# State-space and attention mixer with residual, then grouped top-two expert routing

A Trainium2 kernel in raw Bass, and a series of changes to it. Each change is traced through the code, then its result is given.

The kernel gives each engine its own program inside one block, and the programs meet only through semaphores. The sync engine streams weights through `ring` and later through the expert slots in `eslot`; TensorE multiplies into eight PSUM banks, each with a `full` and a `free` count; ScalarE and VectorE read the banks out. A state-space branch with sine and cosine tables and scans, and an attention branch over chunks of 64 tokens, are merged in `mg`, projected and added into `xr`. Routing then writes per-expert records to DRAM, and GpSimd reads them into `lst`, gathers up to 128 rows per expert into `xe`, and scatters the results from `oe` to `yrow`. The expert steps are software pipelined over 32 experts with SBUF buffers reused every two or four experts, and `overflow` runs further passes when the `most` count exceeds 128.

## The inputs

The reference program's inputs, by name, type and shape:

~~~text
x: float32 [1, 512, 1024]
g_mix: float32 [1, 1024]
w_in: float32 [1, 1024, 3328]
q_norm: float32 [1, 64]
k_norm: float32 [1, 64]
ssm_lambda_re: float32 [1, 32, 64]
ssm_lambda_im: float32 [1, 32, 64]
ssm_log_step: float32 [1, 32]
ssm_b_re: float32 [1, 32, 64, 16]
ssm_b_im: float32 [1, 32, 64, 16]
ssm_c_re: float32 [1, 32, 16, 64]
ssm_c_im: float32 [1, 32, 16, 64]
ssm_d: float32 [1, 32, 16]
ssm_w_glu: float32 [1, 512, 512]
ssm_b_glu: float32 [1, 512]
attn_sinks: float32 [1, 8]
w_ssm_proj: float32 [1, 512, 1024]
w_attn_proj: float32 [1, 512, 1024]
w_out: float32 [1, 1024, 1024]
g_ffn: float32 [1, 1024]
w_group_router: float32 [1, 1024, 4]
b_group_router: float32 [1, 4]
w_expert_router: float32 [1, 4, 1024, 8]
b_expert_router: float32 [1, 4, 8]
w_expert_gate: float32 [1, 4, 8, 1024, 256]
w_expert_up: float32 [1, 4, 8, 1024, 256]
w_expert_down: float32 [1, 4, 8, 256, 1024]
~~~

## The kernel

This version passes the check below. Parts that the changes do not touch are left out, as marked.

~~~python
from contextlib import ExitStack
import numpy as np
import concourse.bass as bass
from concourse import mybir
F32 = mybir.dt.float32
I32 = mybir.dt.int32
ALU = mybir.AluOpType
ACT = mybir.ActivationFunctionType
AX = mybir.AxisListType
P = 128
D = 1024
KD = D // P
T = 512
TT = T // P
CH = 512
NG, SG, NS = 32, 16, 64
ST = NG * NS // P
NH, HD = 8, 64
NKV = 2
PAIRS = NH // 2
QKV = NH * HD + 2 * NKV * HD
CHUNK = 64
NC = T // CHUNK
W_IN = CH + QKV + 2 * D
COLS = 256
BLOCK = KD * COLS
RING = 4
NGRP, EPG = 4, 8
NE = NGRP * EPG
DE = 256
SLOTS = 4
NR = NGRP + NE
EPS = 1e-6
MAGIC = 12582912.0
TWO_PI = 6.283185
NONE = 4096
LN2_HI, LN2_LO = 0.693359375, -2.12194440e-4
C_ID, C_TRI, C_ONE = 0, 128, 256
C_T = 384
C_ROPE = C_T + T
C_GL = C_ROPE + TT * 32
C_I4 = C_GL + 4
C_I8 = C_I4 + NGRP
C_E = C_I8 + EPG
C_REC = C_E + NE
C_Q = C_REC + TT * 8
C_N = C_Q + 1
# ... lines 48 to 71 left out
class Order:
    def __init__(self, eng, sem):
        self.eng, self.sem, self.n = eng, sem, 0
    def mark(self, ins):
        self.n += 1
        ins.then_inc(self.sem, 1)
        return self.n
    def wait(self, n=None):
        self.eng.wait_ge(self.sem, self.n if n is None else n)
    def link(self, ins):
        self.mark(ins)
        self.wait()
class Banks:
    def __init__(self):
        self.used = [0] * 8
        self.of = {}
        self.turn = 0
    def take(self, key, bank=None):
        if bank is None:
            bank = 5 + self.turn % 3
            self.turn += 1
        self.of[key] = (bank, self.used[bank])
        self.used[bank] += 1
def slot_work(t):
    if t < 4:
        return [("qkv", 3 * t + i) for i in range(3)]
    return [("gate", t - 4)]
def plan_banks():
# ... lines 100 to 119 left out
    for tt in range(TT):
        b.take(("qT", tt))
        b.take(("kT", tt))
    for c in range(NC):
        b.take(("score", c), c % 2)
# ... lines 125 to 143 left out
def weight_blocks():
    blocks = [("in", c) for c in range(W_IN // COLS)]
    blocks += [("glu", 0), ("ssm", 0), ("att", 0), ("ssm", 1), ("att", 1)]
    return blocks + [("out", c) for c in range(D // COLS)]
def last_use(kind, c):
    if kind == "in":
        return ("u", 2 * c + 1) if c < 2 else ("qkv", 4 * c - 5) if c < 5 else ("gate", 2 * c - 9)
    return ("o", TT - 1, 1) if kind == "out" else ("glu", 3) if kind == "glu" else (kind, 4 * c + 3)
def build(nc, x, g_mix, w_in, q_norm, k_norm, lam_re, lam_im, log_step, b_re, b_im, c_re, c_im,
          ssm_d, w_glu, b_glu, sinks, w_ssm, w_att, w_out, g_ffn, w_rg, b_rg, w_re, b_er,
          w_eg, w_eu, w_ed, consts, out):
    banks = plan_banks()
# ... lines 156 to 158 left out
    with ExitStack() as ctx:
        def sb(name, shape, dt=F32):
            return ctx.enter_context(nc.sbuf_tensor(name, [P, *shape], dt))
        def sem(name):
            return ctx.enter_context(nc.semaphore(name))
        pb = [ctx.enter_context(nc.psum_tensor(f"bank{i}", [P, 512], F32)) for i in range(8)]
        cst = sb("cst", [C_N])
        xr = sb("xr", [TT, D])
        hT = sb("hT", [KD, T])
        xs = sb("xs", [2, D])
        cw = xs[:, 0, :].rearrange("p (q r m) -> p q r m", q=4, r=2)
        ring = sb("ring", [RING, BLOCK])
        gates = sb("gates", [2 * KD, T])
        slot0 = sb("slot0", [3 * BLOCK])
        slot1 = sb("slot1", [3 * BLOCK])
        slot2 = sb("slot2", [3 * BLOCK])
        qT = sb("qT", [PAIRS, T])
        kT = sb("kT", [NKV, CHUNK + T])
        v_mid = sb("v_mid", [NC // 2 - 1, NKV * HD])
        par = sb("par", [40, ST])
        g1 = sb("g1", [KD])
        g2 = sb("g2", [KD])
        dsk = sb("dsk", [4])
        bgl = sb("bgl", [4])
        qkn = sb("qkn", [2, HD])
        snk = sb("snk", [PAIRS])
        wr = sb("wr", [KD, NR])
        brt = sb("brt", [NR])
        small = sb("small", [64])
        soft = sb("soft", [2, 8, PAIRS])
        nrm = sb("nrm", [4, NH + NKV])
        bgh = sb("bgh", [4])
        none = sb("none", [512], I32)
        rc = sb("rc", [SLOTS, 4], I32)
        idx = sb("idx", [TT, 2], I32)
        most = sb("most", [1], I32)
        ident = cst[:, C_ID:C_ID + P]
        tri = cst[:, C_TRI:C_TRI + P]
        ones = cst[:, C_ONE:C_ONE + P]
        tpos = cst[:, C_T:C_T + T]
        s5 = slot0[:, :].rearrange("p (n t) -> p n t", t=T)
        turn, rot = s5[:, 0], s5[:, 1]
        sin_t = [s5[:, 2], s5[:, 3]]
        cos_t = [s5[:, 4], s5[:, 5]]
        pr = [s5[:, 6 + n] for n in range(4)]
        st_re, st_im = s5[:, 10], s5[:, 11]
        raw_b = [slot0[:, 256 * n:256 * n + 256].rearrange("p (t h) -> p t h", h=SG) for n in range(2)]
        raw_c = [slot0[:, 512 + 256 * n:768 + 256 * n].rearrange("p (q s) -> p q s", s=NS) for n in range(2)]
        blk_b = [slot0[:, 1024 + 512 * n:1536 + 512 * n].rearrange("p (t g h) -> p t g h", g=2, h=SG)
                 for n in range(2)]
        blk_c = [slot0[:, 2048 + 512 * n:2560 + 512 * n].rearrange("p (q g s) -> p q g s", g=2, s=NS)
                 for n in range(2)]
        tmp_b = [slot0[:, 3072 + 256 * n:3328 + 256 * n].rearrange("p (t h) -> p t h", h=SG) for n in range(4)]
        qkv = slot1[:, 0:TT * QKV].rearrange("p (t c) -> p t c", c=QKV)
        kdup = slot1[:, 3072:4096].rearrange("p (t v r d) -> p t v r d", v=NKV, r=2, d=HD)
        prob = [slot1[:, 3072 + 512 * n:3584 + 512 * n].rearrange("p (h k) -> p h k", k=P) for n in range(2)]
        prT = [slot1[:, 4096 + 512 * n:4608 + 512 * n].rearrange("p (h k) -> p h k", k=P) for n in range(2)]
        sqk = slot1[:, 4096:4096 + 640]
        ropet = [slot1[:, 4736:4864], slot1[:, 4864:4928]]
        ropes = [slot1[:, 4928:5056], slot1[:, 5056:5120]]
        bw = slot1[:, 5120:6144].rearrange("p (q r s) -> p q r s", r=2, s=P)
        uT = slot2[:, 0:2048].rearrange("p (c t) -> p c t", t=T)
        yT = slot2[:, 2048:4096].rearrange("p (c t) -> p c t", t=T)
        y2 = slot2[:, 4096:6144].rearrange("p (c t) -> p c t", t=T)
        mg = gates
        sgl = xs[:, 0, :].rearrange("p (n t) -> p n t", t=T)
        mtmp = xs[:, 1, :].rearrange("p (n t) -> p n t", t=T)
        junk = qT[:, 0:2, :].rearrange("p a b -> p (a b)")
        quarter = cst[:, C_Q:C_Q + 1]
        rt = kT[:, :, :].rearrange("p a b -> p (a b)")
        lg = rt[:, 0:144].rearrange("p (t n) -> p t n", n=NR)
        goh = rt[:, 144:160].rearrange("p (t n) -> p t n", n=NGRP)
# ... lines 231 to 242 left out
        xeT = gf[:, 2048:4096].rearrange("p (n k c) -> p n k c", n=2, c=P)
        oe = gf[:, 4096:6144].rearrange("p (n d) -> p n d", d=D)
        hid = gf[:, 6144:6656].rearrange("p (n f) -> p n f", f=DE)
        sg = gf[:, 6656:7168].rearrange("p (n f) -> p n f", f=DE)
        hidT = gf[:, 7168:7680].rearrange("p (n j c) -> p n j c", n=2, c=P)
        lst = gf[:, 7680:8192].bitcast(I32).rearrange("p (i f) -> p i f", f=4)
        eslot = [slot0[:, :], slot1[:, :], slot2[:, :],
                 ring[:, 0:3, :].rearrange("p a b -> p (a b)")]
        hrow = nc.dram_tensor("normed_rows", (T, D), F32, kind="Internal").ap()
        lists = nc.dram_tensor("expert_lists", (T * NE, 4), I32, kind="Internal").ap()
        yrow = nc.dram_tensor("expert_rows", (2 * T, D), F32, kind="Internal").ap()
# ... lines 254 to 261 left out
        par_turn, par_trig = sem("par_turn"), sem("par_trig")
        blk_done = sem("blk_done")
        turns, whole, rot_done, cs_done = sem("turns"), sem("whole_turns"), sem("rot_done"), sem("cs_done")
        prod_done, in_done = sem("rotated_products"), sem("rotated_inputs")
        out_prod, st_done, st_used = sem("state_products"), sem("states_done"), sem("states_used")
        sq_done, qk_done = sem("qk_squares"), sem("qk_normed")
        v_moved = sem("v_moved")
        y_act = sem("y_activated")
        m_done, p_exp, p_done = sem("max_done"), sem("probs_exp"), sem("probs_done")
        y2_done, mg_done = sem("glu_done"), sem("merged_done")
        ssq2_done, rstd2_done, xs2_done = sem("ssq2"), sem("rstd2"), sem("xs2_done")
        row_out = [sem(f"row{n}_stored") for n in range(2)]
        kt_zero, none_set, lists_set = sem("kt_zero"), sem("none_set"), sem("lists_set")
        dexp_in, dexp_out = sem("router_exp_in"), sem("router_exp_out")
        both_done, rec_done, most_done = sem("both_done"), sem("rec_done"), sem("most_done")
        listed, lst_in = sem("listed"), sem("lst_in")
        gu_in = [sem(f"gate_up{s}_loaded") for s in range(SLOTS)]
        dn_in = [sem(f"down{s}_loaded") for s in range(SLOTS)]
        rc_ready, dma_begun = sem("rc_ready"), sem("indirect_dma_begun")
        xe_in = [sem(f"xe{n}_gathered") for n in range(2)]
        xt_full, xt_out = sem("xt_full"), sem("xt_out")
        gu_done, silu_done, hid_done = sem("gate_up_done"), sem("silu_done"), sem("hid_done")
        ht_full, ht_out, dn_done = sem("hidT_full"), sem("hidT_out"), sem("down_done")
        oe_act, oe_dve = sem("oe_act"), sem("oe_dve")
        sc_done = [sem(f"rows{n}_scattered") for n in range(2)]
        moe_done, y_in, out_ready, stored = sem("moe_done"), [sem(f"y_in{t}") for t in range(TT)], \
            sem("out_ready"), sem("stored")
        late = [(dsk[:, :], ssm_d.rearrange("(q g) h -> (g h) q", q=4)),
                (bgl[:, :], b_glu.rearrange("(q p) -> p q", p=P)),
                (g2[:, :], g_ffn.rearrange("(p k) -> p k", k=KD)),
                (qkn[:, 0, :], q_norm.unsqueeze(0).broadcast_to([P, HD])),
                (qkn[:, 1, :], k_norm.unsqueeze(0).broadcast_to([P, HD])),
                (snk[0:HD, :], sinks.rearrange("(a b) -> b a", b=2)[0:1, :].broadcast_to([HD, PAIRS])),
                (snk[HD:P, :], sinks.rearrange("(a b) -> b a", b=2)[1:2, :].broadcast_to([HD, PAIRS])),
                (wr[:, :, 0:NGRP], w_rg.rearrange("(p k) g -> p k g", k=KD)),
                (brt[:, 0:NGRP], b_rg.unsqueeze(0).broadcast_to([P, NGRP])),
                (brt[:, NGRP:NR], b_er.rearrange("(a g) e -> a (g e)", a=1).broadcast_to([P, NE]))]
# ... lines 299 to 302 left out
        def read_out(eng, key):
            b, n = of[key]
            eng.wait_ge(free[b], n + 1)
        def filled(eng, key):
            b, n = of[key]
            eng.wait_ge(full[b], n + 1)
            return pb[b]
        def states_read(eng, t):
            if t % 4 == 3:
                filled(eng, ("y", t // 4))
            else:
                eng.wait_ge(st_used, t + 1 - (t + 1) // 4)
        def wait(eng, s, value):
            if not isinstance(value, int) or value > 0:
                eng.wait_ge(s, value)
        def expert_steps(eng, step):
            for j in range(1, 5):
                step(j // 4, j % 4)
            with eng.Fori(0, 6) as r:
                for j in range(5, 9):
                    step(r + j // 4, j % 4)
            for j in range(29, 32):
                step(j // 4, j % 4)
        def overflow(eng, step):
            eng.wait_ge(most_done, 1)
            count = eng.value_load(most[0:1, 0:1], min_val=0, max_val=T)
            with eng.If(count > P):
                with eng.Fori(1, T // P) as q:
                    with eng.Fori(0, NE // 4) as r:
                        for u in range(4):
                            step(q * 8 + r, u, r * 4 + u)
        @block.sync
        def _(sp):
            for tt in range(TT):
                sp.dma_start(xr[:, tt, :], x[0, tt * P:(tt + 1) * P, :]).then_inc(x_in[tt], 16)
            w_rows = w_in.rearrange("(p k) n -> p k n", k=KD)
            o_rows = w_out.rearrange("(k p) n -> p k n", p=P)
            eg = w_eg.rearrange("g e (p k) f -> (g e) p (k f)", k=KD)
            eu = w_eu.rearrange("g e (p k) f -> (g e) p (k f)", k=KD)
            ed = w_ed.rearrange("g e (p j) d -> (g e) p (j d)", j=2)
            def weights(n, u, e):
                i = n * 4 + u
                wait(sp, gu_done, i - 3)
                sp.dma_start(eslot[u][:, 0:BLOCK], eg[e]).then_inc(gu_in[u], 16)
                sp.dma_start(eslot[u][:, BLOCK:2 * BLOCK], eu[e]).then_inc(gu_in[u], 16)
                wait(sp, dn_done, i - 3)
                sp.dma_start(eslot[u][:, 2 * BLOCK:], ed[e]).then_inc(dn_in[u], 16)
            for n, (kind, c) in enumerate(blocks):
                s = n % RING
                if n >= RING:
                    filled(sp, last_use(*blocks[n - RING]))
                if kind == "in":
                    src = w_rows[:, :, c * COLS:(c + 1) * COLS]
                elif kind == "out":
                    src = o_rows[:, :, c * COLS:(c + 1) * COLS]
                else:
                    w = {"glu": w_glu, "ssm": w_ssm, "att": w_att}[kind]
                    src = w.rearrange("(k p) n -> p k n", p=P)[:, :, c * 512:(c + 1) * 512]
                dst = ring[:, s, :].rearrange("p (k n) -> p k n", k=src.shape[1])
                sp.dma_start(dst, src).then_inc(ring_in[s], 16)
            sp.wait_ge(mg_done, KD)
            weights(0, 0, 0)
            weights(0, 1, 1)
            weights(0, 2, 2)
            filled(sp, ("o", TT - 1, 1))
            weights(0, 3, 3)
            with sp.Fori(1, NE // 4) as r:
                for u in range(4):
                    weights(r, u, r * 4 + u)
            overflow(sp, weights)
            sp.wait_ge(moe_done, 1)
            ys = [slot0[:, 2048 * t:2048 * (t + 1)] for t in range(3)] + [slot1[:, 0:2048]]
            for tt in range(TT):
                sp.dma_start(ys[tt].rearrange("p (c d) -> p c d", c=2),
                             yrow.rearrange("(c t p) d -> t p c d", c=2, p=P)[tt]).then_inc(y_in[tt], 16)
            for tt in range(TT):
                sp.wait_ge(out_ready, tt + 1)
                sp.dma_start(out[0, tt * P:(tt + 1) * P, :], xr[:, tt, :]).then_inc(stored, 16)
            sp.wait_ge(stored, 16 * TT)
        @block.gpsimd
        def _(pool):
            order = Order(pool, pool_order)
            pool.memset(kT[:, :, 0:CHUNK], 0.0).then_inc(kt_zero, 1)
            pool.memset(none[:, :], NONE).then_inc(none_set, 1)
            pool.wait_ge(none_set, 1)
# ... lines 388 to 394 left out
                if t:
                    states_read(pool, t - 1)
                pool.tensor_tensor(st_re, pr[0], pr[2], ALU.subtract).then_inc(st_done, 1)
                pool.wait_ge(out_prod, 2 * t + 2)
                pool.tensor_tensor(st_im, pr[1], pr[3], ALU.add).then_inc(st_done, 1)
            pool.wait_ge(lists_set, 16)
            pool.wait_ge(rec_done, 1)
            for tt in range(TT):
                for c in range(2):
                    pool.indirect_dma_start(lists, bass.IndirectOffsetOnAxis(idx[:, tt, c:c + 1], 0),
                                            rec[:, tt, c, :].bitcast(I32), None,
                                            bounds_check=T * NE - 1, oob_is_err=False).then_inc(listed, 16)
            pool.wait_ge(listed, 16 * 2 * TT)
            pool.dma_start(lst.rearrange("p (q e) f -> p q (e f)", e=NE),
                           lists.rearrange("(q p e) f -> p q (e f)", q=T // P, e=NE)).then_inc(lst_in, 16)
            pool.wait_ge(lst_in, 16)
            for n in range(2):
                pool.wait_ge(row_out[n], 32)
            last_token, last_result = pool.to_reg(T - 1), pool.to_reg(2 * T - 1)
            def gather(n, u):
                i = n * 4 + u
                h = u % 2
                wait(pool, hid_done, i - 3)
                wait(pool, sc_done[h], (n * 2 + (u // 2) - 1) * 16)
                pool.tensor_copy(rc[:, u, :], lst[:, i, :] if isinstance(i, int) else
                                 lst[:, bass.ds(i, 1), :].rearrange("p a f -> p (a f)")).then_inc(rc_ready, 1)
                pool.wait_ge(rc_ready, i + 1)
                wait(pool, xt_full, i - 1)
                pool.sem_inc(dma_begun, 1)
                pool.indirect_dma_start(xe[:, h, :], None, hrow, bass.IndirectOffsetOnAxis(rc[:, u, 0:1], 0),
                                        bounds_check=last_token, oob_is_err=False).then_inc(xe_in[h], 16)
            def scatter(n, u):
                i = n * 4 + u
                pool.wait_ge(oe_act, i + 1)
                pool.wait_ge(oe_dve, i + 1)
                pool.sem_inc(dma_begun, 1)
                pool.indirect_dma_start(yrow, bass.IndirectOffsetOnAxis(rc[:, u, 1:2], 0), oe[:, u % 2, :], None,
                                        bounds_check=last_result, oob_is_err=False).then_inc(sc_done[u % 2], 16)
            def step(n, u):
                if not (isinstance(n, int) and n * 4 + u + 2 >= NE):
                    gather(n + (u + 2) // 4, (u + 2) % 4)
                scatter(n if u else n - 1, (u - 1) % 4)
            gather(0, 0)
            gather(0, 1)
            gather(0, 2)
            expert_steps(pool, step)
            scatter(7, 3)
            for h in range(2):
                pool.wait_ge(sc_done[h], 16 * NE // 2)
            def more(n, u, e):
                gather(n, u)
                scatter(n, u)
                pool.wait_ge(sc_done[u % 2], (n * 2 + (u // 2) + 1) * 16)
            overflow(pool, more)
            pool.memset(none[0:1, 0:1], 0).then_inc(moe_done, 1)
        @block.scalar
        def _(act):
            order = Order(act, act_order)
            def evac(key, dst, src, func=ACT.Copy, **kw):
                b, n = of[key]
                act.wait_ge(full[b], n + 1)
                act.activation(dst, src, func, **kw).then_inc(free[b], 1)
# ... lines 457 to 496 left out
            def table(t):
                act.wait_ge(turns, t + 1)
                act.activation(turn, turn, ACT.Copy, bias=-MAGIC).then_inc(whole, 1)
                act.wait_ge(rot_done, t + 1)
                if t >= 2:
                    act.wait_ge(out_prod, 2 * (t - 2) + 2)
                act.activation(sin_t[t % 2], rot, ACT.Sin, scale=TWO_PI)
                order.link(act.activation(rot, rot, ACT.Abs))
                act.activation(cos_t[t % 2], rot, ACT.Sin, scale=-TWO_PI, bias=quarter).then_inc(cs_done, 1)
            def dense(key):
                b = pb[of[key][0]]
                if key[0] == "qkv":
                    blk, tt = divmod(key[1], TT)
                    evac(key, qkv[:, tt, blk * COLS:(blk + 1) * COLS], b[:, 0:COLS])
                else:
                    evac(key, gates[:, key[1], :], b[:, :], ACT.Tanh, scale=0.5)
# ... lines 513 to 582 left out
            def silu(n, u):
                i = n * 4 + u
                act.wait_ge(gu_done, i + 1)
                wait(act, hid_done, i - 1)
                act.activation(sg[:, u % 2, :], gu[u % 2][:, 0:DE], ACT.Silu).then_inc(silu_done, 1)
            def hidT_out(n, u):
                i = n * 4 + u
                act.wait_ge(ht_full, i + 1)
                wait(act, dn_done, i - 1)
                act.activation(hidT[:, u % 2, :, :], hb[:, 0:DE].rearrange("p (j c) -> p j c", c=P),
                               ACT.Copy).then_inc(ht_out, 1)
            def half_out(n, u):
                i = n * 4 + u
                act.wait_ge(dn_done, i + 1)
                wait(act, sc_done[u % 2], (n * 2 + (u // 2)) * 16)
                act.activation(oe[:, u % 2, 512:D], ob[1][:, :], ACT.Copy).then_inc(oe_act, 1)
            def step(n, u):
                p, v = (n, u - 1) if u else (n - 1, 3)
                hidT_out(p, v)
                silu(n, u)
                half_out(p, v)
# ... lines 604 to 607 left out
            def more(n, u, e):
                silu(n, u)
                hidT_out(n, u)
                half_out(n, u)
            overflow(act, more)
        @block.vector
        def _(dve):
            order = Order(dve, dve_order)
            link, mark = order.link, order.mark
            def rsqrt(y, v, t, done=None):
                link(dve.tensor_scalar(y.bitcast(I32), v.bitcast(I32), -0.5, 1597463007.0, ALU.mult, ALU.add))
                for n in range(3):
                    link(dve.tensor_tensor(t, y, y, ALU.mult))
                    link(dve.scalar_tensor_tensor(t, t, -0.5, v, ALU.mult, ALU.mult))
                    ins = dve.scalar_tensor_tensor(y, t, 1.5, y, ALU.add, ALU.mult)
                    if n == 2 and done is not None:
                        ins.then_inc(done, 1)
                    else:
                        link(ins)
            def exp(y, v, n, r, w):
                link(dve.tensor_scalar(v, v, -87.0, 88.0, ALU.max, ALU.min))
                link(dve.tensor_scalar(n, v, 1.4426950408889634, MAGIC, ALU.mult, ALU.add))
                link(dve.tensor_scalar(n, n, -MAGIC, None, ALU.add))
                link(dve.scalar_tensor_tensor(r, n, -LN2_HI, v, ALU.mult, ALU.add))
                link(dve.scalar_tensor_tensor(r, n, -LN2_LO, r, ALU.mult, ALU.add))
                link(dve.tensor_scalar(y, r, 1 / 5040, None, ALU.mult))
                for k in (720, 120, 24, 6, 2, 1):
                    link(dve.scalar_tensor_tensor(y, y, 1 / k, r, ALU.add, ALU.mult))
                link(dve.tensor_scalar(w.bitcast(I32), n, 127.0, 8388608.0, ALU.add, ALU.mult))
                link(dve.scalar_tensor_tensor(y, y, 1.0, w, ALU.add, ALU.mult))
            lr, li, step_, mag, cyc, t1, t2, t3, cs, sn = (par[:, n, :] for n in (0, 1, 3, 4, 5, 6, 7, 8, 10, 9))
# ... lines 639 to 643 left out
            link(dve.tensor_tensor(cyc, li, step_, ALU.mult))
            link(dve.tensor_scalar(cyc, cyc, 0.15915494309189535, None, ALU.mult))
            link(dve.tensor_scalar(t1, cyc, MAGIC, None, ALU.add))
            link(dve.tensor_scalar(t1, t1, -MAGIC, None, ALU.add))
            dve.tensor_tensor(t2, cyc, t1, ALU.subtract).then_inc(par_turn, 1)
            dve.wait_ge(ssq_done, TT)
            link(dve.tensor_scalar(small[:, 16:20], small[:, 0:4], 1.0 / D, EPS, ALU.mult, ALU.add))
            rsqrt(small[:, 8:12], small[:, 16:20], small[:, 20:24], rstd_done)
            def rows_out(kind, tt, half, g):
                src = filled(dve, (kind, tt, half))[:, :].rearrange("p (k t) -> p k t", t=P)
                ks = slice(4 * half, 4 * half + 4)
                dve.tensor_tensor(hT[:, ks, tt * P:(tt + 1) * P], src,
                                  g[:, ks].unsqueeze(2).broadcast_to([P, 4, P]), ALU.mult
                                  ).then_inc(free[of[(kind, tt, half)][0]], 1)
            dve.wait_ge(gain_in, 16)
            for tt in range(TT):
# ... lines 660 to 665 left out
            mark(dve.tensor_tensor(t2, li, li, ALU.mult))
            link(dve.tensor_scalar(ar, ar, -1.0, None, ALU.add))
            link(dve.tensor_tensor(den, t1, t2, ALU.add))
            mark(dve.reciprocal(den, den))
# ... lines 670 to 680 left out
            fr3, fi3 = (f.unsqueeze(2).broadcast_to([P, ST, SG]) for f in (fr, fi))
            mark(dve.tensor_tensor(tmp_b[0], raw_b[0], fr3, ALU.mult))
            mark(dve.tensor_tensor(tmp_b[1], raw_b[1], fi3, ALU.mult))
            mark(dve.tensor_tensor(tmp_b[2], raw_b[1], fr3, ALU.mult))
            link(dve.tensor_tensor(tmp_b[3], raw_b[0], fi3, ALU.mult))
            for g in range(2):
                h = slice(g * NS, (g + 1) * NS)
                dve.tensor_tensor(blk_b[0][h, :, g, :], tmp_b[0][h], tmp_b[1][h], ALU.subtract)
                dve.tensor_tensor(blk_b[1][h, :, g, :], tmp_b[2][h], tmp_b[3][h], ALU.add)
            dve.wait_ge(cst_in, 16)
            for g in range(2):
                for n in range(2):
                    ins = dve.tensor_scalar(blk_c[n][:, :, g, :], raw_c[n],
                                            cst[:, C_GL + 2 * n + g:C_GL + 2 * n + g + 1], None, ALU.mult)
            ins.then_inc(blk_done, 1)
            def turns_of(t):
                if t == 0:
                    dve.wait_ge(blk_done, 1)
                else:
                    dve.wait_ge(rot_done, t)
                dve.tensor_scalar(turn, tpos, cyc[:, t:t + 1], MAGIC, ALU.mult, ALU.add).then_inc(turns, 1)
            def rot_of(t):
                dve.wait_ge(whole, t + 1)
                wait(dve, cs_done, t)
                dve.scalar_tensor_tensor(rot, tpos, cyc[:, t:t + 1], turn, ALU.mult, ALU.subtract).then_inc(rot_done, 1)
            def y_of(q):
                src = filled(dve, ("y", q))
                dve.scalar_tensor_tensor(yT[:, q, :], uT[:, q, :], dsk[:, q:q + 1], src[:, :], ALU.mult, ALU.add
                                         ).then_inc(free[4], 1)
            def qk_norm(tt):
                dve.wait_ge(sq_done, tt + 1)
                link(dve.tensor_reduce(nrm[:, 0, :], sqk.rearrange("p (h d) -> p h d", d=HD), AX.X, ALU.add))
                link(dve.tensor_scalar(nrm[:, 1, :], nrm[:, 0, :], 1.0 / HD, EPS, ALU.mult, ALU.add))
                rsqrt(nrm[:, 2, :], nrm[:, 1, :], nrm[:, 3, :])
                qk = qkv[:, tt, 0:640].rearrange("p (h d) -> p h d", d=HD)
                link(dve.tensor_tensor(qk, qk, nrm[:, 2, :].unsqueeze(2).broadcast_to([P, NH + NKV, HD]), ALU.mult))
                q = qk[:, 0:NH, :]
                mark(dve.tensor_tensor(q, q, qkn[:, 0:1, :].broadcast_to([P, NH, HD]), ALU.mult))
# ... lines 719 to 733 left out
            dve.wait_ge(late_in, 16 * len(late))
            dve.tensor_scalar(bgh[:, :], bgl[:, :], 0.5, None, ALU.mult)
            turns_of(0)
            rot_of(0)
            for t in range(ST):
# ... lines 739 to 754 left out
                z_im = mark(dve.tensor_tensor_scan(pr[3], decay, pr[2], 0.0, ALU.mult, ALU.add))
                order.wait(z_re)
                dve.tensor_tensor(pr[0], pr[1], co, ALU.mult)
                order.wait(z_im)
                dve.tensor_tensor(pr[2], pr[3], si, ALU.mult).then_inc(out_prod, 1)
                dve.wait_ge(out_prod, 2 * t + 1)
# ... lines 761 to 769 left out
            def maxima(c):
                lo = CHUNK if c == 0 else 0
                z = soft[:, c % 2]
                s = filled(dve, ("score", c))[:, :].rearrange("p (h k) -> p h k", k=P)
                link(dve.tensor_reduce(z[:, 0, :], s[:, :, lo:P], AX.X, ALU.max))
                link(dve.scalar_tensor_tensor(z[:, 1, :], z[:, 0, :], HD ** -0.5, snk[:, :], ALU.mult, ALU.max))
                dve.tensor_scalar(z[:, 2, :], z[:, 1, :], -1.0, None, ALU.mult)
                dve.tensor_tensor(z[:, 5, :], snk[:, :], z[:, 1, :], ALU.subtract).then_inc(m_done, 1)
            def normalise(c):
                lo = CHUNK if c == 0 else 0
                z = soft[:, c % 2]
                dve.wait_ge(p_exp, c + 1)
                link(dve.tensor_tensor(z[:, 6, :], z[:, 3, :], z[:, 4, :], ALU.add))
                link(dve.reciprocal(z[:, 7, :], z[:, 6, :]))
                pc = prob[c % 2][:, :, lo:P]
                dve.tensor_tensor(pc, pc, z[:, 7, :].unsqueeze(2).broadcast_to([P, PAIRS, P - lo]), ALU.mult
                                  ).then_inc(p_done, 1)
            def attended(c):
                src = filled(dve, ("pv", c))
                dve.tensor_copy(qT[:, :, c * CHUNK:(c + 1) * CHUNK],
                                src[:, 0:PAIRS * CHUNK].rearrange("p (h t) -> p h t", t=CHUNK)).then_inc(free[4], 1)
# ... lines 791 to 802 left out
            for j in range(KD):
# ... lines 804 to 809 left out
                read_out(dve, ("att", j))
                dve.tensor_tensor(mg[:, j, :], mg[:, j, :], mtmp[:, j % 2, :], ALU.add).then_inc(mg_done, 1)
            def residual(tt):
                for half in range(2):
                    src = filled(dve, ("o", tt, half))
                    xh = xr[:, tt, half * 512:(half + 1) * 512]
                    dve.scalar_tensor_tensor(xh, src[:, :], 0.5, xh, ALU.mult, ALU.add
                                             ).then_inc(free[of[("o", tt, half)][0]], 1)
                dve.wait_ge(ssq2_done, tt + 1)
                v = small[:, 40 + tt:41 + tt]
                link(dve.tensor_scalar(v, small[:, 24 + tt:25 + tt], 1.0 / D, EPS, ALU.mult, ALU.add))
                rsqrt(small[:, 32 + tt:33 + tt], v, small[:, 44 + tt:45 + tt], rstd2_done)
            def logits(tt):
                for half in range(2):
                    rows_out("hT", tt, half, g2)
                src = filled(dve, ("logit", tt))
                dve.tensor_tensor(lg[:, tt, :], src[:, 0:NR], brt[:, :], ALU.add).then_inc(free[4], 1)
# ... lines 827 to 832 left out
            def over(a, n):
                return a.unsqueeze(2).broadcast_to([P, TT, n])
            def first_best(v, one, tmp, iota, n, best, at):
                link(dve.tensor_reduce(best, v, AX.X, ALU.max))
                link(dve.tensor_tensor(one, v, over(best, n), ALU.is_equal))
                link(dve.scalar_tensor_tensor(tmp, one, -64.0, iota.unsqueeze(1).broadcast_to([P, TT, n]),
                                              ALU.mult, ALU.add))
                link(dve.tensor_reduce(at, tmp, AX.X, ALU.min))
                link(dve.tensor_tensor(one, tmp, over(at, n), ALU.is_equal))
# ... lines 842 to 851 left out
            for c in range(2):
                mark(dve.tensor_tensor(ohe[c].rearrange("p t (g e) -> p t g e", e=EPG),
                                       goh.unsqueeze(3).broadcast_to([P, TT, NGRP, EPG]),
                                       oh[c].unsqueeze(2).broadcast_to([P, TT, NGRP, EPG]), ALU.mult))
            order.wait()
            dve.tensor_tensor(both, ohe[0], ohe[1], ALU.add).then_inc(both_done, 1)
            mark(dve.tensor_copy(rec.bitcast(I32), cst[:, C_REC:C_Q].bitcast(I32).rearrange("p (t c f) -> p t c f", c=2, f=4)))
# ... lines 859 to 868 left out
            for c in range(2):
                mark(dve.tensor_tensor(ohe[c], ohe[c], place, ALU.mult))
            order.wait()
            for c in range(2):
                mark(dve.tensor_reduce(st4[8 + c], ohe[c], AX.X, ALU.add))
            order.wait()
            for c in range(2):
                ins = dve.tensor_copy(idx[:, :, c], st4[8 + c])
# ... lines 877 to 880 left out
            def rows_turned(n, u):
                i = n * 4 + u
                dve.wait_ge(xt_full, i + 1)
                wait(dve, gu_done, i - 1)
                for half in range(2):
                    ks = slice(4 * half, 4 * half + 4)
                    ins = dve.tensor_tensor(xeT[:, u % 2, ks, :], tb[half][:, :].rearrange("p (k c) -> p k c", c=P),
                                            g2[:, ks].unsqueeze(2).broadcast_to([P, 4, P]), ALU.mult)
                ins.then_inc(xt_out, 1)
            def hidden(n, u):
                i = n * 4 + u
                dve.wait_ge(silu_done, i + 1)
                dve.wait_ge(rc_ready, i + 1)
                wait(dve, ht_full, i - 1)
                dve.scalar_tensor_tensor(hid[:, u % 2, :], gu[u % 2][:, DE:2 * DE], rc[:, u, 2:3].bitcast(F32),
                                         sg[:, u % 2, :], ALU.mult, ALU.mult).then_inc(hid_done, 1)
            def half_out(n, u):
                i = n * 4 + u
                dve.wait_ge(dn_done, i + 1)
                wait(dve, sc_done[u % 2], (n * 2 + (u // 2)) * 16)
                dve.tensor_copy(oe[:, u % 2, 0:512], ob[0][:, :]).then_inc(oe_dve, 1)
            def step(n, u, last=False):
                if not (isinstance(n, int) and n * 4 + u + 1 >= NE):
                    rows_turned(n + (u + 1) // 4, (u + 1) % 4)
                hidden(n, u)
                half_out(n if u else n - 1, (u - 1) % 4)
# ... lines 907 to 911 left out
            def more(n, u, e):
                rows_turned(n, u)
                hidden(n, u)
                half_out(n, u)
# ... lines 916 to 923 left out
        def _(pe):
            def begin(key):
                b, n = of[key]
                if n:
                    pe.wait_ge(free[b], n)
                return pb[b]
            def end(key, ins):
                ins.then_inc(full[of[key][0]], 1)
            def weight(kind, c):
                n = block_at[(kind, c)]
                pe.wait_ge(ring_in[n % RING], 16 * (n // RING + 1))
                return ring[:, n % RING, :].rearrange("p (k n) -> p k n", k=KD if kind in ("in", "out") else 4)
            def product(dst, pairs):
                for n, (lhsT, rhs) in enumerate(pairs):
                    ins = pe.matmul(dst, lhsT, rhs, start=(n == 0), stop=(n == len(pairs) - 1))
                return ins
            def turn_rows(kind, tt, rows):
                for half in range(2):
                    b = begin((kind, tt, half))
                    for k in range(4):
                        ins = pe.transpose(b[:, k * P:(k + 1) * P], rows[:, 4 * half + k::KD], ident)
                    end((kind, tt, half), ins)
# ... lines 946 to 976 left out
            def inputs_of(t):
                rows = slice(32 * (t % 4), 32 * (t % 4) + 32)
                for ri in range(2):
                    key = ("bu", t, ri)
                    b = begin(key)
                    end(key, pe.matmul(b[:, :], bw[rows, t // 4, ri, :], uT[rows, t // 4, :], start=True, stop=True))
# ... lines 983 to 1029 left out
            def scores(c):
                lo = CHUNK if c == 0 else 0
                b = begin(("score", c))
                for h in range(NH):
                    r = slice((h % 2) * HD, (h % 2 + 1) * HD)
                    ins = pe.matmul(b[r, (h // 2) * P + lo:(h // 2 + 1) * P], qT[r, h // 2, c * CHUNK:(c + 1) * CHUNK],
                                    kT[r, h // (NH // NKV), c * CHUNK + lo:c * CHUNK + P], start=True, stop=True)
                end(("score", c), ins)
            def turn_probs(c):
                lo = CHUNK if c == 0 else 0
                pe.wait_ge(p_done, c + 1)
                b = begin(("pT", c))
                for h in range(PAIRS):
                    ins = pe.transpose(b[0:P - lo, h * P:(h + 1) * P], prob[c % 2][:, h, lo:P], ident)
                end(("pT", c), ins)
# ... lines 1045 to 1083 left out
            def project(tt):
                for half in range(2):
                    for c in range(2):
                        weight("out", 2 * half + c)
                    s = block_at[("out", 2 * half)] % RING
                    w = ring[:, s:s + 2, :].rearrange("p c (k n) -> p c k n", k=KD)
                    b = begin(("o", tt, half))
                    end(("o", tt, half), product(b[:, :], [(hTm[:, k, tt * P:(tt + 1) * P], w[:, :, k, :])
                                                           for k in range(KD)]))
            def route(tt):
                pe.wait_ge(xs2_done, tt + 1)
                turn_rows("hT", tt, xs[:, tt % 2, :])
                for half in range(2):
                    read_out(pe, ("hT", tt, half))
                b = begin(("logit", tt))
                end(("logit", tt), product(b[:, 0:NR], [(hT[:, k, tt * P:(tt + 1) * P], wr[:, k, :]) for k in range(KD)]))
# ... lines 1100 to 1119 left out
            def turn_tile(n, u):
                i = n * 4 + u
                h = u % 2
                pe.wait_ge(xe_in[h], (n * 2 + (u // 2) + 1) * 16)
                wait(pe, xt_out, i)
                for k in range(KD):
                    ins = pe.transpose(tb[k // 4][:, (k % 4) * P:(k % 4 + 1) * P], xe[:, h, k::KD], ident)
                ins.then_inc(xt_full, 1)
            def gate_up(n, u):
                i = n * 4 + u
                pe.wait_ge(xt_out, i + 1)
                pe.wait_ge(gu_in[u], (n + 1) * 32)
                wait(pe, hid_done, i - 1)
                w = eslot[u][:, 0:2 * BLOCK].rearrange("p (m k f) -> p m k f", m=2, k=KD)
                product(gu[u % 2][:, :], [(xeT[:, u % 2, k, :], w[:, :, k, :]) for k in range(KD)]).then_inc(gu_done, 1)
            def turn_hidden(n, u):
                i = n * 4 + u
                pe.wait_ge(hid_done, i + 1)
                wait(pe, ht_out, i)
                for j in range(2):
                    ins = pe.transpose(hb[:, j * P:(j + 1) * P], hid[:, u % 2, j::2], ident)
                ins.then_inc(ht_full, 1)
            def down(n, u):
                i = n * 4 + u
                pe.wait_ge(ht_out, i + 1)
                pe.wait_ge(dn_in[u], (n + 1) * 16)
                wait(pe, oe_act, i)
                wait(pe, oe_dve, i)
                w = eslot[u][:, 2 * BLOCK:3 * BLOCK].rearrange("p (j d) -> p j d", j=2)
                for half in range(2):
                    ins = product(ob[half][:, :], [(hidT[:, u % 2, j, :], w[:, j, half * 512:(half + 1) * 512])
                                                   for j in range(2)])
                ins.then_inc(dn_done, 1)
            def step(n, u):
                p, v = (n, u - 1) if u else (n - 1, 3)
                turn_hidden(p, v)
                if not (isinstance(n, int) and n * 4 + u + 1 >= NE):
                    turn_tile(n + (u + 1) // 4, (u + 1) % 4)
                gate_up(n, u)
                down(p, v)
# ... lines 1160 to 1165 left out
            def more(n, u, e):
                turn_tile(n, u)
                gate_up(n, u)
                turn_hidden(n, u)
                down(n, u)
            overflow(pe, more)
_INS = ["x", "g_mix", "w_in", "q_norm", "k_norm", "ssm_lambda_re", "ssm_lambda_im", "ssm_log_step",
# ... lines 1173 to 1175 left out
def kernel(**inputs):
# ... lines 1177 to 1186 left out
    for name, a in arrays.items():
        args.append(nc.dram_tensor(name, a.shape, mybir.dt.from_np(a.dtype), kind="ExternalInput").ap())
    out = nc.dram_tensor("out_x", (1, T, D), F32, kind="ExternalOutput").ap()
# ... lines 1190 to 1193 left out
~~~

## The check

Each version is built for the chip and then run in the instruction-level simulator with its race detector on. The run must end, and the outputs must be finite and agree with the reference within bounds. A version can fail by a data race (a PSUM bank conflict among them), a semaphore race, a deadlock, NaN or inf, wrong values, a read of memory that it has not written, or a refusal by the build. The simulator fills memory that was never written with NaN and refuses most reads of bytes that still belong to an earlier tile.

## Change 1, to the kernel above

This one passes the check and is taken as given; a later change starts from it.

~~~diff
--- before.py
+++ after.py
@@ -410,7 +410,6 @@
             pool.wait_ge(lst_in, 16)
             for n in range(2):
                 pool.wait_ge(row_out[n], 32)
-            last_token, last_result = pool.to_reg(T - 1), pool.to_reg(2 * T - 1)
             def gather(n, u):
                 i = n * 4 + u
                 h = u % 2
@@ -420,16 +419,14 @@
                                  lst[:, bass.ds(i, 1), :].rearrange("p a f -> p (a f)")).then_inc(rc_ready, 1)
                 pool.wait_ge(rc_ready, i + 1)
                 wait(pool, xt_full, i - 1)
-                pool.sem_inc(dma_begun, 1)
                 pool.indirect_dma_start(xe[:, h, :], None, hrow, bass.IndirectOffsetOnAxis(rc[:, u, 0:1], 0),
-                                        bounds_check=last_token, oob_is_err=False).then_inc(xe_in[h], 16)
+                                        bounds_check=T - 1, oob_is_err=False).then_inc(xe_in[h], 16)
             def scatter(n, u):
                 i = n * 4 + u
                 pool.wait_ge(oe_act, i + 1)
                 pool.wait_ge(oe_dve, i + 1)
-                pool.sem_inc(dma_begun, 1)
                 pool.indirect_dma_start(yrow, bass.IndirectOffsetOnAxis(rc[:, u, 1:2], 0), oe[:, u % 2, :], None,
-                                        bounds_check=last_result, oob_is_err=False).then_inc(sc_done[u % 2], 16)
+                                        bounds_check=2 * T - 1, oob_is_err=False).then_inc(sc_done[u % 2], 16)
             def step(n, u):
                 if not (isinstance(n, int) and n * 4 + u + 2 >= NE):
                     gather(n + (u + 2) // 4, (u + 2) % 4)
~~~

## Change 2, on top of change 1

~~~diff
--- before.py
+++ after.py
@@ -277,7 +277,7 @@
         listed, lst_in = sem("listed"), sem("lst_in")
         gu_in = [sem(f"gate_up{s}_loaded") for s in range(SLOTS)]
         dn_in = [sem(f"down{s}_loaded") for s in range(SLOTS)]
-        rc_ready, dma_begun = sem("rc_ready"), sem("indirect_dma_begun")
+        rc_ready = sem("rc_ready")
         xe_in = [sem(f"xe{n}_gathered") for n in range(2)]
         xt_full, xt_out = sem("xt_full"), sem("xt_out")
         gu_done, silu_done, hid_done = sem("gate_up_done"), sem("silu_done"), sem("hid_done")
@@ -336,7 +336,7 @@
             for tt in range(TT):
                 sp.dma_start(xr[:, tt, :], x[0, tt * P:(tt + 1) * P, :]).then_inc(x_in[tt], 16)
             w_rows = w_in.rearrange("(p k) n -> p k n", k=KD)
-            o_rows = w_out.rearrange("(k p) n -> p k n", p=P)
+            o_rows = w_out.rearrange("(p k) n -> p k n", k=KD)
             eg = w_eg.rearrange("g e (p k) f -> (g e) p (k f)", k=KD)
             eu = w_eu.rearrange("g e (p k) f -> (g e) p (k f)", k=KD)
             ed = w_ed.rearrange("g e (p j) d -> (g e) p (j d)", j=2)
~~~

The change drops the `dma_begun` semaphore and reads the rows of `w_out` in the order `(p k)` instead of `(k p)`. Two things are to be checked: whether `hTm[:, k]` and `w[:, :, k, :]` in `project` hold the same contraction row on each partition, and whether no remaining statement needs `dma_begun`.

An `out` block lands in `ring[:, s, :]` viewed as 8 slices of 256 columns. With `(k p) n -> p k n`, slice k on partition p is row 128k + p of `w_out`; with `(p k) n -> p k n` it is row 8p + k. `project` pairs `hTm[:, k, tt * P:(tt + 1) * P]` with `w[:, :, k, :]`, and the matmul contracts over the partitions. The left operand is untouched: the version it starts from computes the right sum with row 128k + p, and the `ssm` and `att` blocks, 512 columns for four values of `j`, likewise cut features into runs of 128.

The two orders agree only where 127k = 7p, that is at k = 0, p = 0 and at k = 7, p = 127. The other 1022 of the 1024 products meet a wrong row: feature 1 (k = 0, p = 1) is multiplied by row 8.

For `dma_begun`, the version it starts from has already lost both increments, so the diff removes only its declaration. The shapes still fit and every number is finite, but `residual` adds half of a wrong product into `xr`.

Verdict: it gives wrong values.

Result: the version gave wrong values.

~~~text
output 0 (1, 512, 1024): relative error 1.410e+00 (under 2e-2 is asked for); farthest at (0, 276, 740): 40.24266815185547 for -43.75761795043945
~~~

## Change 3, to the kernel above

~~~diff
--- before.py
+++ after.py
@@ -414,8 +414,8 @@
             def gather(n, u):
                 i = n * 4 + u
                 h = u % 2
+                wait(pool, xe_in[h], (n * 2 + (u // 2) - 1) * 16)
                 wait(pool, hid_done, i - 3)
-                wait(pool, sc_done[h], (n * 2 + (u // 2) - 1) * 16)
                 pool.tensor_copy(rc[:, u, :], lst[:, i, :] if isinstance(i, int) else
                                  lst[:, bass.ds(i, 1), :].rearrange("p a f -> p (a f)")).then_inc(rc_ready, 1)
                 pool.wait_ge(rc_ready, i + 1)
~~~

The change makes `gather` wait on `xe_in[h]` instead of `sc_done[h]` before it rewrites `rc[:, u, :]`. Two things are to be checked: whether the scatter of four experts earlier has finished reading `rc[:, u, 1:2]` when the `tensor_copy` overwrites it, and whether the value awaited on `xe_in[h]` is unambiguous while a later gather on that semaphore is in flight.

Slot 0 of `rc` is first rewritten for expert 4. In the pool program `step(0, 1)` issues `scatter(0, 0)`, whose indirect DMA reads `rc[:, 0, 1:2]` as offsets; `step(0, 2)` then calls `gather(1, 0)`, whose `tensor_copy` writes `rc[:, 0, :]`. The end of that read is signalled only by the scatter's 16 on `sc_done[0]`.

Before the copy, `gather` now waits for `xe_in[0]` at (2 + 0 - 1) * 16 = 16 and for `hid_done` at 1. Both come from expert 0's gather and its `hidden`, which precede the filling of `oe` and so the scatter itself. The Trainium skill, "DMA: Bandwidth & Descriptors", gives the full completion increment as the ordering available, and this path does not await it. The copy can therefore overwrite offsets that the scatter is still reading.

The awaited 16 is itself unambiguous. Gather 2 shares `xe_in[0]` but starts after `xt_full` reaches 1, and `turn_tile(0, 0)` had awaited 16 first. It is gather 0's count, and it says nothing about scatter 0, so the write of `rc` races.

Verdict: it fails with a data race.

Result: the version failed with a data race.

~~~text
RaceCondition: Single-core race (core 0)
WRITE(rc) without proper synchronization with prior op READ(rc) that updates rows0_scattered to 16, but this WRITE only waited on rows0_scattered >= 0.
Prior Instruction I-470 :  PL DMACopy out=[dt.float32@expert_rows_set:[[1024, 1024], [1, 1024]]] in=[dt.float32@gates_set+4096:[[8192, 128], [1, 1024]], dt.int32@rc_set+1:[[16, 128], [1, 1]], R[Pool_val_1023_447]] queue=qPoolDynamic mode=Copy oob_is_err=False cce_op=AluOpType.bypass single_packet=False ant_dge_precooked=False  update:S[rows0_scattered]+=16
Current Instruction I-473 :  PL TensorCopy wait:S[hid_done]>=1 out=[dt.int32@rc_set:[[16, 128], [1, 4]]] in=[dt.int32@gates_set+7696:[[8192, 128], [1, 4]]]  update:S[rc_ready]++1
~~~

## Change 4, to the kernel above

~~~diff
--- before.py
+++ after.py
@@ -190,6 +190,7 @@
         bgh = sb("bgh", [4])
         none = sb("none", [512], I32)
         rc = sb("rc", [SLOTS, 4], I32)
+        to = sb("to", [SLOTS], I32)
         idx = sb("idx", [TT, 2], I32)
         most = sb("most", [1], I32)
         ident = cst[:, C_ID:C_ID + P]
@@ -277,7 +278,7 @@
         listed, lst_in = sem("listed"), sem("lst_in")
         gu_in = [sem(f"gate_up{s}_loaded") for s in range(SLOTS)]
         dn_in = [sem(f"down{s}_loaded") for s in range(SLOTS)]
-        rc_ready, dma_begun = sem("rc_ready"), sem("indirect_dma_begun")
+        rc_ready, to_ready, dma_begun = sem("record_ready"), sem("result_row_ready"), sem("indirect_dma_begun")
         xe_in = [sem(f"xe{n}_gathered") for n in range(2)]
         xt_full, xt_out = sem("xt_full"), sem("xt_out")
         gu_done, silu_done, hid_done = sem("gate_up_done"), sem("silu_done"), sem("hid_done")
@@ -425,10 +426,14 @@
                                         bounds_check=last_token, oob_is_err=False).then_inc(xe_in[h], 16)
             def scatter(n, u):
                 i = n * 4 + u
+                wait(pool, sc_done[u % 2], (n * 2 + (u // 2) - 1) * 16)
+                pool.tensor_copy(to[:, u:u + 1], lst[:, i, 1:2] if isinstance(i, int) else
+                                 lst[:, bass.ds(i, 1), 1:2].rearrange("p a f -> p (a f)")).then_inc(to_ready, 1)
+                pool.wait_ge(to_ready, i + 1)
                 pool.wait_ge(oe_act, i + 1)
                 pool.wait_ge(oe_dve, i + 1)
                 pool.sem_inc(dma_begun, 1)
-                pool.indirect_dma_start(yrow, bass.IndirectOffsetOnAxis(rc[:, u, 1:2], 0), oe[:, u % 2, :], None,
+                pool.indirect_dma_start(yrow, bass.IndirectOffsetOnAxis(to[:, u:u + 1], 0), oe[:, u % 2, :], None,
                                         bounds_check=last_result, oob_is_err=False).then_inc(sc_done[u % 2], 16)
             def step(n, u):
                 if not (isinstance(n, int) and n * 4 + u + 2 >= NE):
~~~

The change adds a buffer `to`, into which `scatter` copies the result rows from `lst`, and uses it as the scatter's offsets in place of `rc[:, u, 1:2]`. Two things are to be checked: whether the `sc_done[u % 2]` wait orders the rewrite of `to[:, u:u + 1]` after its earlier reader, and whether `to_ready` counts to `i + 1` on every path, `overflow` included.

`to[:, u:u + 1]` is read by the DMA of scatter `i` and next written by the `tensor_copy` of scatter i + 4. At i = 4 the new wait asks for `sc_done[0]` at (2 + 0 - 1) * 16 = 16, with scatters 0 and 2 already issued on it. Scatter 2 was held until `oe_act` and `oe_dve` reached 3, and each `half_out` for expert 2 had first waited for `sc_done[0]` at 16. The 16 is therefore scatter 0's alone, and its read of `to[:, 0:1]` is over. The same offset of one scatter holds for every later `i`. For experts 0 to 3 the values are -16 or 0, which `wait` drops, and each slot is fresh.

`to_ready` rises once per scatter. `expert_steps` makes steps 1 to 31, each scattering the expert before it, and `scatter(7, 3)` is the thirty-second, so the waits for 1 to 32 are met. In `overflow`, i = 32q + 4r + u runs from 32 to 127 with one scatter each, meeting 33 to 128. `lst` has 512 / 4 = 128 records, so index 127 exists.

Verdict: it passes the check.

Result: the version passed the check.
